# A change to a kernel

A Trainium2 kernel in Tile for eight cores. Each change is traced through the code before it is run; then its result is given, and at the end why.

## The inputs

From the reference program:

~~~python
D_MODEL = 1024
BATCH = 1
SEQ = 1024
DEPTH = 1
N_MIXERS = 2
FNET_GROUPS = 8
FNET_GROUP_DIM = D_MODEL // FNET_GROUPS
DIFF_HEADS = 8
DK = D_MODEL // (2 * DIFF_HEADS)
DV = 2 * DK
QK_WIDTH = DIFF_HEADS * 2 * DK
V_WIDTH = DIFF_HEADS * DV
Q_BLOCK = 128
ALIBI_MAX_BIAS = 8.0
D_FF = 2816
CONV_WIDTH = 3
LN_EPS = 1e-5
ALPHA = (2.0 * DEPTH) ** 0.25
BETA = (8.0 * DEPTH) ** -0.25
kernel_name = "hybrid_fnet_diffattn_encoder"
_drawn_inputs = setup_float32
def setup_float32(seed: int = 0) -> dict:
    key = jax.random.key(0)
    keys = iter(jax.random.split(key, 64))
    def nrm(shape, scale):
        return jax.random.normal(next(keys), shape, jnp.float32) * scale
    def gain(n):
        return 1.0 + nrm((n,), 0.02)
    d = {}
    d["x"] = nrm((BATCH, SEQ, D_MODEL), 1.0)
    d["c"] = nrm((BATCH, D_MODEL), 1.0)
    def ada(prefix):
        d[prefix + "ada_w"] = nrm((D_MODEL, 6 * D_MODEL), 0.5 * D_MODEL ** -0.5)
        d[prefix + "ada_b"] = nrm((6 * D_MODEL,), 0.01)
    def ln(name):
        d[name + "_g"] = gain(D_MODEL)
        d[name + "_b"] = nrm((D_MODEL,), 0.01)
    def ffn(prefix):
        d[prefix + "ffn_w_up"] = nrm((D_MODEL, 2 * D_FF), BETA * D_MODEL ** -0.5)
        d[prefix + "ffn_conv_w"] = nrm((CONV_WIDTH, 2 * D_FF), CONV_WIDTH ** -0.5)
        d[prefix + "ffn_conv_b"] = nrm((2 * D_FF,), 0.01)
        d[prefix + "ffn_w_down"] = nrm((D_FF, D_MODEL), BETA * D_FF ** -0.5)
    ada("l0_")
    d["l0_fnet_w_out"] = nrm((D_MODEL, D_MODEL), BETA * D_MODEL ** -0.5)
    ln("l0_ln_mix")
    ffn("l0_")
    ln("l0_ln_ffn")
    ada("l1_")
    w_qk = nrm((D_MODEL, 2 * QK_WIDTH), D_MODEL ** -0.5)
    w_v = nrm((D_MODEL, V_WIDTH), BETA * D_MODEL ** -0.5)
    d["l1_attn_w_in"] = jnp.concatenate([w_qk, w_v], axis=1)
    d["l1_attn_lambda_q1"] = nrm((DK,), 0.1)
    d["l1_attn_lambda_k1"] = nrm((DK,), 0.1)
    d["l1_attn_lambda_q2"] = nrm((DK,), 0.1)
    d["l1_attn_lambda_k2"] = nrm((DK,), 0.1)
    d["l1_attn_subln_g"] = gain(DV)
    d["l1_attn_w_out"] = nrm((V_WIDTH, D_MODEL), BETA * V_WIDTH ** -0.5)
    ln("l1_ln_mix")
    ffn("l1_")
    ln("l1_ln_ffn")
    return d
def setup_float32(seed=0):
    import zlib
    import numpy as np
    out = dict(_drawn_inputs(seed))
    spreads = {}
    factors = {'l0_ada_b': 8.0,
     'l0_ln_mix_g': 7.338,
     'l0_ln_mix_b': 14.852,
     'l0_ffn_conv_b': 64.0,
     'l0_ln_ffn_g': 8.004,
     'l0_ln_ffn_b': 16.336,
     'l0_ffn_w_up': 3.813,
     'l0_ffn_conv_w': 3.782,
     'l0_ffn_w_down': 3.751}
    for name, (base, spread) in spreads.items():
        noise = np.random.default_rng([zlib.crc32(name.encode()), seed]).standard_normal(out[name].shape)
        drawn = base * np.exp(spread * noise) if base else spread * noise
        out[name] = __import__('jax').numpy.asarray(drawn.astype(out[name].dtype))
    for name, factor in factors.items():
        out[name] = (out[name] * factor).astype(out[name].dtype)
    return out
def setup_inputs():
    return {k: jnp.asarray(v).astype(jnp.bfloat16) for k, v in setup_float32(0).items()}
~~~

## The kernel

This version passes the check below.

~~~python
import math
import numpy as np
import ml_dtypes
import concourse.bass as bass
from concourse import mybir
from concourse.libnrt import (
    TRN2_NUM_CORES_PER_NODE,
    PhysicalAddress,
    get_dma_mask_from_physical,
    logical_to_physical_core_id,
)
BF = mybir.dt.bfloat16
F32 = mybir.dt.float32
AF = mybir.ActivationFunctionType
OP = mybir.AluOpType
MESH = ("core_a", "core_b", "hbm")
G8 = [list(range(8))]
D = 1024
FF = 2816
FS = FF // 8
CH = [(0, 128), (128, 128)]
EPS = 1e-5
ALPHA = 2.0 ** 0.25
def input_shard_spec():
    return {"x": (None, MESH, None), "l0_ada_b": (None,)}
def _tables():
    s = np.arange(256)[:, None]
    m = np.arange(128)[None, :]
    ang = lambda k: 2 * np.pi * ((s * k) % 1024) / 1024
    blocks = []
    for r in (1, 3, 0, 2):
        c, sn = np.cos(ang(4 * m + r)), np.sin(ang(4 * m + r))
        if r == 0:
            sn[:, 0] = np.cos(ang(np.array([[512]])))[:, 0]
        blocks += [c, sn]
    seq = np.stack(blocks, axis=1).reshape(2, 128, 8, 128).transpose(1, 0, 2, 3)
    d = np.arange(128)
    a2 = 2 * np.pi * ((d[:, None] * d[None, :]) % 128) / 128
    norm = 1.0 / math.sqrt(1024 * 128)
    ch = np.concatenate([np.cos(a2) * norm, -np.sin(a2) * norm, np.sin(a2) * norm, np.eye(128)], axis=1)
    bf = ml_dtypes.bfloat16
    return np.ascontiguousarray(seq).astype(bf), ch.astype(bf)
def kernel(tc, ins, outs):
    nc = tc.nc
    seq_np, ch_np = _tables()
    seq_d = nc.inline_tensor(seq_np, name="dft_seq")
    ch_d = nc.inline_tensor(ch_np, name="dft_ch")
    NOSYNC = mybir.DependencyInfo(mybir.DependencyClass.NoSync, mybir.DependencyReason.DATA)
    SYNC = mybir.DependencyInfo(mybir.DependencyClass.Sync, mybir.DependencyReason.DATA)
    ET = mybir.EngineType
    with tc.sbuf_pool(name="sb", bufs=1) as p, tc.psum_pool(name="ps", bufs=1) as pp:
        T = lambda shape, dt, name, tag=None: p.tile(shape, dt, name=name, tag=tag or name)
        P = lambda shape, bank, name, dt=F32: pp.tile(shape, dt, name=name, tag=name, offset=bank * 2048)
        last = [None]
        after = [None]
        def load(out, in_):
            i = nc.sync.dma_start(out=out, in_=in_).ins
            if last[0] is not None:
                tc.add_manual_dep(i, last[0].name, NOSYNC, reason="load order")
            if after[0] is not None:
                tc.add_manual_dep(i, after[0].name, SYNC, reason="load start")
                after[0] = None
            last[0] = i
            return i
        hx = T([128, 8, 128], BF, "hx")
        fr = T([128, 8, 128], BF, "fr")
        ma = [T([128, 8, 3], F32, f"ma{i}") for i in range(2)]
        hall = [[T([128, 8, n, 64], BF, f"hall{a}{j}") for j, n in enumerate((2, 2, 4))] for a in range(2)]
        gr = [T([128, 8, 128], BF, f"gr{t}") for t in range(2)] + [T([128, 6, 128], BF, "gr2")]
        al = T([128, 4, 8, 256], BF, "al")
        def main(cc):
            sems = iter(cc.sems)
            def send(out, src, pattern, kind, **sizes):
                s = next(sems)
                inc = cc.remote_dma_broadcast_einops(out, src, remote_sem=s, **{kind: pattern}, sizes=sizes or None)
                return lambda: cc.wait_inc(s, inc, acquire=[out])
            A2A = ("R p S f -> S p R f", "rearrange")
            AG = ("R p f -> S p R f", "repeat")
            x = T([128, D], BF, "x")
            for h in range(2):
                nc.scalar.dma_start(out=x[:, h * 512:(h + 1) * 512], in_=ins["x"][0, :, h * 512:(h + 1) * 512])
            c8 = T([8, 128], BF, "c8")
            nc.scalar.dma_start(out=c8[:], in_=ins["c"][0].rearrange("(k p) -> k p", p=128))
            chm = T([128, 512], BF, "chm")
            nc.scalar.dma_start(out=chm[:], in_=ch_d[:, :])
            cd, ident = chm[:, 0:128], chm[:, 384:512]
            seq = T([128, 2, 8, 128], BF, "seq")
            eps_t = T([128, 2], F32, "eps_t")
            nc.vector.memset(eps_t[:, 0:1], EPS)
            nc.vector.memset(eps_t[:, 1:2], EPS / (ALPHA * ALPHA))
            warm = T([128, 2], F32, "warm")
            nc.scalar.activation(out=warm[:, 0:1], in_=eps_t[:, 0:1], func=AF.Sqrt)
            pid = nc.sync.partition_id()
            vpid = nc.vector.partition_id()
            ada = ins["l0_ada_w"].rearrange("(k p) n -> p k n", p=128)
            adb = ins["l0_ada_b"]
            aw = {}
            ab = [T([128, 3], BF, f"ab{i}") for i in range(2)]
            def load_ada(i, between=None):
                aw[i] = T([128, 8, 384], BF, f"aw{i}", tag="aw")
                for h in range(2):
                    if h and between:
                        load_gm(between)
                    load(aw[i][:, 4 * h:4 * h + 4], ada[:, 4 * h:4 * h + 4, bass.ds(pid * 384 + i * 3072, 384)])
                load(ab[i][:], adb[bass.ds(pid * 384 + i * 3072, 384)].rearrange("(q p) -> p q", p=128))
            load_ada(0)
            load(seq[:, :, 0:2], seq_d[:, :, 0:2])
            dz = T([128, 512], BF, "dz")
            nc.vector.memset(dz[:], 0.0)
            def spin(n, bank, rhs=None):
                if n == 0:
                    return
                t = P([128, 512], bank, f"spin{len(spins)}")
                spins.append(t)
                for _ in range(n):
                    nc.tensor.matmul(t[:], dz[:, 0:128], dz[:] if rhs is None else rhs, start=True, stop=True)
            spins = []
            spin(11, 7)
            st = T([128, 2, 6], F32, "st0")
            for h in range(2):
                nc.vector.bn_stats(out=st[:, h, :], in_=x[:, h * 512:(h + 1) * 512])
            mv0 = T([128, 2], F32, "mv0")
            rs0 = T([128, 1], F32, "rs0")
            nc.vector.bn_aggr(out=mv0[:], in_=st[:])
            nc.scalar.activation(out=rs0[:], in_=mv0[:, 1:2], func=AF.Sqrt, bias=eps_t[:, 0:1])
            nc.vector.reciprocal(out=rs0[:], in_=rs0[:])
            hn = T([128, D], BF, "hn")
            hn_i = nc.vector.tensor_scalar(out=hn[:], in0=x[:], scalar1=mv0[:, 0:1], scalar2=rs0[:], op0=OP.subtract, op1=OP.mult).ins
            wait_hx = send(hx[:], hn[:].rearrange("p (s f) -> p s f", s=8), *A2A)
            s8 = T([8, 128], BF, "s8")
            nc.scalar.activation(out=s8[:], in_=c8[:], func=AF.Silu)
            cps = P([128, 8], 6, "cps", BF)
            nc.tensor.transpose(cps[:], s8[:], chm[0:8, 384:392])
            cs = T([128, 8], BF, "cs")
            nc.scalar.copy(out=cs[:], in_=cps[:])
            nc.scalar.activation(out=warm[:, 0:1], in_=eps_t[:, 0:1], func=AF.Sqrt)
            rotf = T([128, 256], F32, "rotf")
            nc.scalar.copy(out=rotf[:, 0:128], in_=ident)
            nc.scalar.copy(out=rotf[:, 128:256], in_=ident)
            rot = lambda lanes: rotf[:, lanes:lanes + 128]
            after[0] = hn_i
            load(seq[:, :, 2:4], seq_d[:, :, 2:4])
            load(seq[:, :, 4:8], seq_d[:, :, 4:8])
            wo = T([128, 8, D], BF, "wo")
            wod = ins["l0_fnet_w_out"].rearrange("(g p) n -> p g n", p=128)
            def load_wo(*parts):
                for g, h0, *h1 in parts:
                    c = slice(512 * h0, 512 * (h1[0] if h1 else h0 + 1))
                    load(wo[:, g, c], wod[:, g, c])
            load_wo((0, 0, 2), (1, 0))
            def ada_matmuls(i, bank):
                mps = P([128, 3], bank, f"mps{i}")
                for q in range(3):
                    for k in range(8):
                        nc.tensor.matmul(mps[:, q:q + 1], aw[i][:, k, q * 128:(q + 1) * 128], cs[:, k:k + 1], start=(k == 0), stop=(k == 7))
                return mps
            def ada_vectors(i, mps):
                mo = T([128, 3], F32, f"mo{i}")
                mo_i = nc.vector.tensor_tensor(out=mo[:], in0=mps[:], in1=ab[i][:], op=OP.add).ins
                return ma[i][:].rearrange("p r q -> p (r q)"), send(ma[i][:], mo[:], *AG), mo_i
            mps = ada_matmuls(0, 7)
            spin(2, 6)
            wait_hx()
            he = T([128, 4, 128], BF, "he")
            ho = T([128, 4, 128], BF, "ho")
            nb = T([128, 2, 128], BF, "nb")
            hee = T([128, 2, 128], BF, "hee")
            heo = T([128, 2, 128], BF, "heo")
            nc.vector.tensor_tensor(out=ho[:], in0=hx[:, 0:4], in1=hx[:, 4:8], op=OP.subtract)
            nc.vector.tensor_tensor(out=nb[:], in0=hx[:, 6:8], in1=hx[:, 2:4], op=OP.subtract)
            ma1, wait_ma1, mo_i = ada_vectors(0, mps)
            after[0] = mo_i
            load_wo((1, 1), (2, 0, 2), (3, 0, 2), (4, 0, 2), (5, 0))
            nc.vector.tensor_tensor(out=he[:], in0=hx[:, 0:4], in1=hx[:, 4:8], op=OP.add)
            nc.vector.tensor_tensor(out=hee[:], in0=he[:, 0:2], in1=he[:, 2:4], op=OP.add)
            nc.vector.tensor_tensor(out=heo[:], in0=he[:, 0:2], in1=he[:, 2:4], op=OP.subtract)
            a_, b_ = ho[:, 0:2], ho[:, 2:4]
            Pt = T([128, 514], BF, "Pt")
            Qt = T([128, 514], BF, "Qt")
            nc.gpsimd.memset(Qt[:, 0:514:512], 0.0)
            C1, S1, C3, S3, C0, S0, C2, S2 = range(8)
            plans = [
                ("po", 0, [[(a_, C1), (nb, S1)], [(a_, C3), (b_, S3)]]),
                ("qo", 1, [[(a_, S1), (b_, C1)], [(a_, S3), (nb, C3)]]),
                ("ee", 2, [[(hee, C0)], [(hee, S0)]]),
                ("eo", 3, [[(heo, C2)], [(heo, S2)]]),
            ]
            sc1 = T([128, 1], F32, "sc1")
            shv = T([128, 1], BF, "shv")
            chs = T([128, 384], BF, "chs")
            for nm, bank, groups in plans:
                ps = P([128, 2, 128], bank, nm)
                for q, terms in enumerate(groups):
                    mm = [(src, tb, i) for src, tb in terms for i in range(2)]
                    for n, (src, tb, i) in enumerate(mm):
                        nc.tensor.matmul(ps[:, q, :], src[:, i, :], seq[:, i, tb, :], start=(n == 0), stop=(n == len(mm) - 1))
                t4 = lambda t: t[:, 0:512].rearrange("p (m q) -> p q m", q=4)
                if nm == "po":
                    nc.scalar.copy(out=t4(Pt)[:, 1::2, :], in_=ps[:])
                elif nm == "qo":
                    nc.vector.tensor_copy(out=t4(Qt)[:, 1::2, :], in_=ps[:])
                elif nm == "ee":
                    nc.vector.tensor_copy(out=Pt[:, 0:512:4], in_=ps[:, 0, :])
                    nc.vector.tensor_copy(out=Pt[:, 512:513], in_=ps[:, 1, 0:1])
                    nc.vector.tensor_copy(out=Qt[:, 4:512:4], in_=ps[:, 1, 1:128])
                else:
                    nc.scalar.copy(out=Pt[:, 2:512:4], in_=ps[:, 0, :])
                    nc.scalar.copy(out=Qt[:, 2:512:4], in_=ps[:, 1, :])
            wait_ma1()
            nc.vector.tensor_scalar(out=sc1[:], in0=ma1[:, bass.ds(vpid + 8, 1)], scalar1=1.0, scalar2=None, op0=OP.add)
            nc.vector.tensor_scalar(out=shv[:], in0=ma1[:, bass.ds(vpid, 1)], scalar1=1024.0, scalar2=None, op0=OP.mult)
            nc.vector.tensor_scalar(out=chs[:], in0=chm[:, 0:384], scalar1=sc1[:], scalar2=None, op0=OP.mult)
            fT = T([128, D], BF, "fT")
            fq = [P([128, 256], bank, f"fq{j}") for j, bank in enumerate((4, 6, 5, 7))]
            cols = (slice(0, 256), slice(256, 512), slice(512, 256, -1), slice(256, 0, -1))
            for j, sl in enumerate(cols):
                nc.tensor.matmul(fq[j][:], chs[:, 0:128], Pt[:, sl], start=True, stop=False)
                if j == 0:
                    nc.tensor.matmul(fq[0][:, 0:1], cd, shv[:], start=False, stop=False)
            for j, sl in enumerate(cols):
                nc.tensor.matmul(fq[j][:], chs[:, 128:256] if j < 2 else chs[:, 256:384], Qt[:, sl], start=False, stop=True)
            for j in range(4):
                o = fT[:, 256 * j:256 * j + 256]
                if j % 2:
                    nc.scalar.copy(out=o, in_=fq[j][:])
                else:
                    ft_i = nc.vector.tensor_copy(out=o, in_=fq[j][:]).ins
            wait_fr = send(fr[:], fT[:].rearrange("p (s f) -> p s f", s=8), *A2A)
            def gate_columns(i, col):
                gc = T([128, 8], BF, f"gc{i}")
                nc.vector.tensor_scalar(out=gc[:], in0=col, scalar1=1.0 / ALPHA, scalar2=None, op0=OP.mult)
                return gc
            def gate_rows(i, gc, bank, parts):
                w, l = D // parts, 128 // parts
                ps = P([128, w], bank, f"gps{i}")
                for c in range(w // 128):
                    for h in range(parts):
                        k = h * (w // 128) + c
                        nc.tensor.matmul(ps[h * l:(h + 1) * l, c * 128:(c + 1) * 128], gc[:, k:k + 1].to_broadcast([128, l]), ident, start=True, stop=True)
                return ps
            gps = gate_rows(0, gate_columns(0, ma1[:, 16:24]), 6, 2)
            g1b = T([128, 512], BF, "g1b")
            nc.scalar.copy(out=g1b[:], in_=gps[:])
            spin(5, 0)
            xh = T([128, 2, 512], BF, "xh")
            gm = {nm: T([128, w], BF, nm) for nm, w in (("mix_g", 512), ("mix_b", 512), ("ffn_g", 256), ("ffn_b", 256))}
            def load_gm(nm):
                w = gm[nm].shape[1]
                l = w // 8
                load(gm[nm][:], ins["l0_ln_" + nm].rearrange("(h w) -> h w", w=w)[:, None, :].to_broadcast([D // w, l, w]))
            after[0] = ft_i
            load_wo((5, 1), (6, 0, 2), (7, 0, 2))
            for h in range(2):
                load(xh[h * 64:h * 64 + 64], ins["x"][0].rearrange("(a q) d -> q a d", q=64)[:, :, h * 512:(h + 1) * 512])
            load_ada(1, "mix_g")
            load_gm("mix_b")
            wu = T([128, 8, 2, FS], BF, "wu")
            wud = ins["l0_ffn_w_up"].rearrange("(k p) (h n) -> p k h n", p=128, h=2)
            KO = [0, 4, 1, 5, 2, 6, 3, 7]
            def load_wu(ks):
                for k in ks:
                    load(wu[:, k], wud[:, k, :, bass.ds(pid * FS, FS)])
            load_wu(KO[:4])
            same = T([128, 128], F32, "same")
            lane = T([128, 4, 6], F32, "lane")
            nc.vector.tensor_tensor(out=same[:], in0=rot(0), in1=rot(32), op=OP.add)
            nc.vector.tensor_tensor(out=same[:], in0=same[:], in1=rot(64), op=OP.add)
            nc.vector.tensor_tensor(out=same[:], in0=same[:], in1=rot(96), op=OP.add)
            nc.vector.memset(lane[:], 0.0)
            for j in range(4):
                nc.vector.memset(lane[32 * j:32 * j + 32, j, :], 1.0)
            wait_fr()
            yp = [P([128, 512], 4 + a, f"yp{a}") for a in range(2)]
            for a, gs in ((0, range(7)), (1, range(2)), (0, (7,)), (1, range(2, 8))):
                for g in gs:
                    for h in range(2):
                        nc.tensor.matmul(yp[a][h * 64:h * 64 + 64, :], fr[:, g, a * 64:a * 64 + 64], wo[:, g, h * 512:(h + 1) * 512], start=(g == 0), stop=(g == 7))
            ma2 = None
            sc2 = T([128, 8], F32, "sc2")
            cwf = T([128, 7, 4], F32, "cwf")
            h2 = [T([128, 8, 64], BF, f"h2{a}") for a in range(2)]
            x1 = [T([128, 512], BF, f"x1{a}") for a in range(2)]
            wait_h = [[None] * 3, [None] * 3]
            h2_i = [None, None]
            def front(a):
                bank = (6, 5)[a]
                tile = lambda nm, w=512, dt=BF: T([128, w], dt, f"{nm}a{a}")
                y, z, m, xn = (tile("res_" + c) for c in "yzmn")
                def means(nm, src, which):
                    s6, mv, rs = (tile(nm + c, w, F32) for c, w in (("s6", 6), ("mv", 2), ("rs", 1)))
                    sp = P([128, 2, 6], bank, f"{nm}sp{a}")
                    nc.vector.bn_stats(out=s6[:], in_=src)
                    yield
                    for h in range(2):
                        nc.tensor.matmul(sp[:, h, :], rot(64 * h), s6[:], start=True, stop=True)
                    yield
                    nc.vector.bn_aggr(out=mv[:], in_=sp[:])
                    nc.scalar.activation(out=rs[:], in_=mv[:, 1:2], func=AF.Sqrt, bias=eps_t[:, which:which + 1])
                    yield mv[:, 0:1], rs[:]
                if a:
                    yc = tile("res_c")
                    nc.scalar.copy(out=yc[:], in_=yp[a][:])
                    yield "c"
                    nc.vector.tensor_tensor(out=y[:], in0=yc[:], in1=g1b[:], op=OP.mult)
                else:
                    nc.vector.tensor_tensor(out=y[:], in0=yp[a][:], in1=g1b[:], op=OP.mult)
                yield "y"
                nc.vector.tensor_tensor(out=z[:], in0=y[:], in1=xh[:, a, :], op=OP.add)
                yield "z"
                for l, mr in zip("bsa", means("mz", z[:], 1)):
                    yield l
                mu, rs = mr
                nc.vector.scalar_tensor_tensor(out=m[:], in0=z[:], scalar=mu, in1=gm["mix_g"][:], op0=OP.subtract, op1=OP.mult)
                yield "m"
                nc.vector.reciprocal(out=rs, in_=rs)
                yield "r"
                nc.vector.scalar_tensor_tensor(out=x1[a][:], in0=m[:], scalar=rs, in1=gm["mix_b"][:], op0=OP.mult, op1=OP.add)
                yield "x"
                for l, mr in zip("BSA", means("mx", x1[a][:], 0)):
                    yield l
                mu, rs = mr
                nc.vector.reciprocal(out=rs, in_=rs)
                nc.vector.tensor_scalar(out=xn[:], in0=x1[a][:], scalar1=mu, scalar2=rs, op0=OP.subtract, op1=OP.mult)
                yield "N"
                tp = [P([128, 2, 128], (7, 3 + 2 * a)[e], f"tp{a}{e}", BF) for e in range(2)]
                for c in range(4):
                    nc.tensor.transpose(tp[c % 2][:, c // 2, :], xn[:, c * 128:(c + 1) * 128], ident)
                yield "T"
                for c in range(4):
                    for h in range(2):
                        k = c + 4 * h
                        src, dst = tp[c % 2][:, c // 2, h * 64:h * 64 + 64], h2[a][:, 2 * c + h, :]
                        if c % 2:
                            i = nc.scalar.activation(out=dst, in_=src, func=AF.Identity, scale=sc2[:, k:k + 1], bias=ma2[:, k:k + 1])
                        else:
                            i = nc.vector.tensor_scalar(out=dst, in0=src, scalar1=sc2[:, k:k + 1], scalar2=ma2[:, k:k + 1], op0=OP.mult, op1=OP.add)
                h2_i[a] = i.ins
                for j, (c, n) in enumerate(((0, 2), (2, 2), (4, 4))):
                    wait_h[a][j] = send(hall[a][j][:].rearrange("p r c q -> p r (c q)"), h2[a][:, c:c + n].rearrange("p c q -> p (c q)"), *AG)
                yield "H"
            def h_rows(a, k):
                c, h = k % 4, k // 4
                return hall[a][min(c, 2)][:, :, h + (2 if c == 3 else 0), :]
            us = {}
            x1p = [P([128, 2, 256], bank, f"x1p{a}") for a, bank in ((0, 6), (1, 4))]
            def quarter_rows(a):
                for b in range(2):
                    for j in range(4):
                        lane0 = 64 * (j // 2) + 32 * b
                        nc.tensor.matmul(x1p[a][32 * j:32 * j + 32, b, :], ident[:, lane0:lane0 + 32], x1[a][:, (j % 2) * 256:(j % 2) * 256 + 256], start=True, stop=True)
            def conv_columns():
                cwp = P([128, 7, 4], 1, "cwp", BF)
                for hf in range(2):
                    for c in range(2):
                        nc.tensor.transpose(cwp[:, hf * 3 + c, :], cv[:, hf, c * 128:c * 128 + 128], chm[0:4, 384:388])
                    for b in range(2):
                        nc.tensor.transpose(cwp[64 * b:64 * b + 64, hf * 3 + 2, :], cv[:, hf, 256:320], chm[0:4, 384:388])
                        l = 64 * (1 - hf) + 32 * b
                        nc.tensor.transpose(cwp[l:l + 32, 6, :], cv[:, hf, 320:352], chm[0:4, 384:388])
                return cwp
            edge = [T([128, 2, 10], BF, f"edge{i}") for i in range(3)]
            for e in edge:
                nc.vector.memset(e[:], 0.0)
            BLOCKS = {(0, 1): [(0, 8, 0)], (0, 0): [(0, 8, 2)], (1, 1): [(0, 4, 0), (4, 4, 1)], (1, 0): [(0, 4, 2), (4, 2, 3), (6, 2, 7)]}
            def open_up(t):
                for hf in (1, 0):
                    us[t, hf] = [P([128, n, 2, 64], bank, f"u{t}{hf}{r}") for r, n, bank in BLOCKS[t, hf]]
            def up(t, hf, part, r0, n, a, k):
                o = CH[t][0]
                b0 = r0 - BLOCKS[t, hf][part][0]
                nc.tensor.matmul(us[t, hf][part][:, b0:b0 + n, a, :], wu[:, k, hf, o:o + 128], h_rows(a, k)[:, r0:r0 + n], start=(a == 0 and k == 0), stop=(a == 1 and k == 7))
            FIRST = [(k, hf) for k in KO for hf in (1, 0)]
            def up_first(steps):
                for k, hf in steps:
                    for h in range(2):
                        up(0, hf, 0, 4 * h, 4, 0, k)
            ups = 0
            fronts = [front(0), front(1)]
            cv = T([4, 2, FS], BF, "cv")
            for word in ("0yzb 1c 1y 0s spin3 0am ada1 0r 0x mo1 0B spin4 1z 0S spin5 0A 0N 1b 0T mod2 0H 1s 1a gate2 spin5 1mrx 1B copies 1S up up up 1A 1N 1T up up up 1H up up up quarters").split():
                if word == "ada1":
                    mps = ada_matmuls(1, 1)
                elif word == "mo1":
                    ma2, wait_ma2, mo1_i = ada_vectors(1, mps)
                    after[0] = mo1_i
                    load(cv[0:3], ins["l0_ffn_conv_w"].rearrange("w (h f) -> w h f", h=2)[:, :, bass.ds(pid * FS, FS)])
                    load(cv[3:4], ins["l0_ffn_conv_b"][None, :].rearrange("w (h f) -> w h f", h=2)[:, :, bass.ds(pid * FS, FS)])
                    load_wu(KO[4:])
                elif word == "mod2":
                    wait_ma2()
                    nc.vector.tensor_scalar(out=sc2[:], in0=ma2[:, 8:16], scalar1=1.0, scalar2=None, op0=OP.add)
                    gc2 = gate_columns(1, ma2[:, 16:24])
                elif word == "gate2":
                    gps = gate_rows(1, gc2, 2, 4)
                    cwp = conv_columns()
                    quarter_rows(0)
                elif word == "copies":
                    g2b = T([128, 256], BF, "g2b")
                    nc.scalar.copy(out=g2b[:], in_=gps[:])
                    nc.scalar.copy(out=cwf[:], in_=cwp[:])
                elif word == "quarters":
                    quarter_rows(1)
                elif word == "up":
                    if not us:
                        open_up(0)
                        wait_h[0][0]()
                    elif ups in (4, 8):
                        wait_h[0][ups // 4]()
                    up_first(FIRST[ups:ups + 1])
                    ups += 1
                elif word[:4] == "spin":
                    spin(int(word[4:]), 0)
                else:
                    for l in word[1:]:
                        assert next(fronts[int(word[0])]) == l
            tc.keep_in_program_order(nc.gpsimd.memset(al[:], 0.0))
            nc.scalar.activation(out=warm[:, 1:2], in_=eps_t[:, 0:1], func=AF.Gelu)
            after[0] = h2_i[1]
            wd = T([128, 2, 8, D], BF, "wd")
            wd2 = T([128, 6, D], BF, "wd2")
            wds = ins["l0_ffn_w_down"].rearrange("(r f) n -> f r n", r=8)
            for t, (o, n) in enumerate(CH[:2]):
                for r in range(0, 8, 2):
                    load(wd[:, t, r:r + 2], wds[o:o + n, r:r + 2])
            wdr = ins["l0_ffn_w_down"].rearrange("(r g f) n -> r f g n", r=8, f=16)
            for r in range(8):
                load(wd2[16 * r:16 * r + 16], wdr[r][:, 16:22])
            load_gm("ffn_g")
            load_gm("ffn_b")
            x1q = T([128, 2, 2, 256], BF, "x1q")
            wait_g = {}
            up_first(FIRST[ups:])
            for hf in (1, 0):
                for j, ks in enumerate((KO[:2], KO[2:4], KO[4:])):
                    if hf:
                        wait_h[1][j]()
                    for k in ks:
                        for h in range(2):
                            up(0, hf, 0, 4 * h, 4, 1, k)
            for a in range(2):
                nc.vector.tensor_copy(out=x1q[:, a], in_=x1p[a][:])
            A2A_G = "R (i f) S q -> S (R f) i q", "rearrange"
            f_, v_, gl_, ga_ = {}, {}, {}, {}
            def conv(t, hf):
                us_ = [u[:].rearrange("p r a q -> p (r a q)") for u in us[t, hf]]
                ff = T([128, D], F32, f"f{t}{hf}", tag=f"f{hf}" if t == 0 else f"f1{hf}")
                vv = v_[t, hf] = T([128, D], BF, f"v{t}{hf}", tag=f"v{t}{hf}")
                w = lambda i: cwf[:, hf * 3 + t, i:i + 1]
                def stt(out, u, i, add):
                    nc.vector.scalar_tensor_tensor(out=out, in0=u, scalar=w(i), in1=add, op0=OP.mult, op1=OP.add)
                c0 = 0
                for h, u in enumerate(us_):
                    m = u.shape[1]
                    c1 = c0 + m
                    nc.scalar.activation(out=ff[:, c0:c1], in_=u, func=AF.Identity, scale=w(1), bias=w(3))
                    yield
                    stt(ff[:, c0 + 1:c1], u[:, 0:m - 1], 0, ff[:, c0 + 1:c1])
                    if h:
                        before = us_[h - 1]
                        stt(ff[:, c0:c0 + 1], before[:, before.shape[1] - 1:], 0, ff[:, c0:c0 + 1])
                        stt(vv[:, c0 - 1:c0], u[:, 0:1], 2, ff[:, c0 - 1:c0])
                    stt(vv[:, c0:c1 - 1], u[:, 1:m], 2, ff[:, c0:c1 - 1])
                    c0 = c1
                    yield
                nc.vector.tensor_copy(out=vv[:, D - 1:D], in_=ff[:, D - 1:D])
                yield
            half = lambda nm, tag, dt=BF: T([128, D], dt, nm, tag=tag)[:, 0:512].rearrange("p (r q) -> p r q", q=64)
            ALL = slice(0, 8)
            uz, uy1, uy0 = (P([128, 8, 64], 4 + i, "u" + nm) for i, nm in enumerate(("z", "y1", "y0")))
            es = P([128, 3, 2, 8], 7, "es")
            def up_rest(u, hf, a, l, o, n, k):
                nc.tensor.matmul(u[l:l + n], wu[:, k, hf, o:o + n], h_rows(a, k), start=(k == 0), stop=(k == 7))
            def edge_conv(x, u, ci, swap, nm, f, vtag):
                w = lambda i: cwf[:, ci, i:i + 1]
                e = edge[x]
                ef = e[:].rearrange("p a b -> p (a b)")
                nc.scalar.copy(out=e[:, :, 0:8], in_=u[:, :, 0:64:63].rearrange("p r q -> p q r"))
                nc.scalar.activation(out=f, in_=u[:], func=AF.Identity, scale=w(1), bias=w(3))
                yield
                for l in range(0, 128, swap):
                    a = (l // swap) % 2
                    src = l + swap - 2 * swap * a
                    mv = ef[:, a:a + 18].rearrange("p (x y) -> p x y", y=9)[:, :, 0:8]
                    nc.tensor.matmul(es[l:l + swap, x], ident[:, src:src + swap], mv, start=True, stop=True)
                yield
                v = half("v" + nm, vtag)
                stt = lambda out, u, i, add: nc.vector.scalar_tensor_tensor(out=out, in0=u, scalar=w(i), in1=add, op0=OP.mult, op1=OP.add)
                stt(f[:, :, 1:64], u[:, :, 0:63], 0, f[:, :, 1:64])
                yield v
                stt(f[:, :, 0], es[:, x, 1], 0, f[:, :, 0])
                stt(v[:, :, 0:63], u[:, :, 1:64], 2, f[:, :, 0:63])
                stt(v[:, :, 63], es[:, x, 0], 2, f[:, :, 63])
                yield
            for hf in (1, 0):
                for _ in conv(0, hf):
                    pass
            for k in KO:
                for hf in range(2):
                    for a in range(2):
                        up_rest(uz, hf, a, 64 * (1 - hf) + 32 * a, 320, 32, k)
            for u, hf in ((uy1, 1), (uy0, 0)):
                for k in KO:
                    for a in range(2):
                        up_rest(u, hf, a, 64 * a, 256, 64, k)
            fzy = T([128, D], F32, "fzy0", tag="f1")[:].rearrange("p (x r q) -> p x r q", x=2, q=64)
            cz = edge_conv(0, uz, 6, 32, "z", fzy[:, 0], "v11")
            cy1 = edge_conv(1, uy1, 5, 64, "y1", half("fy1", "f0", F32), "v10")
            cy0 = edge_conv(2, uy0, 2, 64, "y0", fzy[:, 1], "v01")
            next(cz)
            gl0 = T([128, D], BF, "glu0", tag="gl0")
            ga0 = T([128, D], BF, "ga0")
            nc.scalar.activation(out=gl0[:], in_=v_[0, 1][:], func=AF.Gelu)
            nc.gpsimd.tensor_tensor(out=ga0[:], in0=gl0[:], in1=v_[0, 0][:], op=OP.mult)
            wait_g[0] = send(gr[0][:], ga0[:].rearrange("p (s f) -> p s f", s=8), *A2A)
            open_up(1)
            def up_one(hf, part, ks):
                r0, n, _ = BLOCKS[1, hf][part]
                for k in ks:
                    for a in range(2):
                        up(1, hf, part, r0, n, a, k)
            up_one(1, 0, KO[:4])
            next(cy1)
            next(cy0)
            for c in (cz, cy1, cy0):
                next(c)
            up_one(1, 0, KO[4:])
            up_one(1, 1, KO)
            for part in range(3):
                up_one(0, part, KO)
            vz, vy1, vy0 = (next(c) for c in (cz, cy1, cy0))
            glz, gly = half("glz", "gl1"), half("gly", "gl0")
            next(cz)
            nc.scalar.activation(out=glz[64:128], in_=vz[0:64], func=AF.Gelu)
            next(cy1)
            next(cy0)
            c11 = conv(1, 1)
            next(c11)
            nc.scalar.activation(out=gly, in_=vy1, func=AF.Gelu)
            gaz = T([128, 8, 64], BF, "gaz")
            gay = T([128, 8, 64], BF, "gay")
            nc.gpsimd.tensor_tensor(out=gaz[64:128], in0=glz[64:128], in1=vz[64:128], op=OP.mult)
            nc.gpsimd.tensor_tensor(out=gay[:], in0=gly, in1=vy0, op=OP.mult)
            wait_z = [send(gr[2][:, 4:6, 64 * a:64 * a + 64], gaz[64 + 32 * a:96 + 32 * a], *A2A_G, f=16) for a in range(2)]
            wait_z += [send(gr[2][:, 0:4, 64 * a:64 * a + 64], gay[64 * a:64 * a + 64], *A2A_G, f=16) for a in range(2)]
            wait_g[2] = lambda: [w() for w in wait_z]
            c10 = conv(1, 0)
            next(c11)
            next(c11)
            next(c10)
            for _ in c11:
                pass
            gl1 = T([128, D], BF, "glu1", tag="gl1")
            ga1 = T([128, D], BF, "ga1")
            next(c10)
            next(c10)
            nc.scalar.activation(out=gl1[:], in_=v_[1, 1][:], func=AF.Gelu)
            nc.gpsimd.tensor_tensor(out=ga1[:, 0:510], in0=gl1[:, 0:510], in1=v_[1, 0][:, 0:510], op=OP.mult)
            next(c10)
            next(c10)
            nc.vector.tensor_tensor(out=ga1[:, 510:766], in0=gl1[:, 510:766], in1=v_[1, 0][:, 510:766], op=OP.mult)
            next(c10)
            next(c10)
            nc.vector.tensor_tensor(out=ga1[:, 766:D], in0=gl1[:, 766:D], in1=v_[1, 0][:, 766:D], op=OP.mult)
            wait_g[1] = send(gr[1][:], ga1[:].rearrange("p (s f) -> p s f", s=8), *A2A)
            nc.scalar.activation(out=warm[:, 0:1], in_=eps_t[:, 0:1], func=AF.Sqrt)
            y2 = [P([128, 256], 4 + i, f"y2{i}") for i in range(4)]
            def down(i, t):
                for r in range(8 if t < 2 else 6):
                    w = wd[:, t, r] if t < 2 else wd2[:, r]
                    for j in range(4):
                        nc.tensor.matmul(y2[i][32 * j:32 * j + 32, :], gr[t][:, r, 32 * i:32 * i + 32], w[:, 256 * j:256 * j + 256], start=(t == 0 and r == 0), stop=(t == 1 and r == 7))
            fin = T([128, 4, 256], BF, "fin")
            def back_chain(i):
                t = f"b{i}"
                y, z, m = (T([128, 256], BF, f"res_{c}b{i}") for c in "yzm")
                s6, s24 = T([128, 6], F32, "s6" + t), T([128, 4, 6], F32, "s24" + t)
                sp = P([128, 4, 6], i, "sp" + t)
                mv, rs = T([128, 2], F32, "mv" + t), T([128, 1], F32, "rs" + t)
                flat = lambda x: x[:].rearrange("p a b -> p (a b)")
                nc.vector.tensor_tensor(out=y[:], in0=y2[i][:], in1=g2b[:], op=OP.mult)
                yield
                nc.vector.tensor_tensor(out=z[:], in0=y[:], in1=x1q[:, i // 2, i % 2], op=OP.add)
                yield
                nc.vector.bn_stats(out=s6[:], in_=z[:])
                yield
                nc.vector.tensor_tensor(out=s24[:], in0=s6[:, None, :].to_broadcast([128, 4, 6]), in1=lane[:], op=OP.mult)
                yield
                nc.tensor.matmul(flat(sp), same[:], flat(s24), start=True, stop=True)
                yield
                nc.vector.bn_aggr(out=mv[:], in_=sp[:])
                nc.scalar.activation(out=rs[:], in_=mv[:, 1:2], func=AF.Sqrt, bias=eps_t[:, 1:2])
                yield
                nc.vector.scalar_tensor_tensor(out=m[:], in0=z[:], scalar=mv[:, 0:1], in1=gm["ffn_g"][:], op0=OP.subtract, op1=OP.mult)
                yield
                nc.vector.reciprocal(out=rs[:], in_=rs[:])
                yield
                nc.vector.scalar_tensor_tensor(out=fin[:, i], in0=m[:], scalar=rs[:], in1=gm["ffn_b"][:], op0=OP.mult, op1=OP.add)
                yield
            back = [back_chain(i) for i in range(4)]
            wait_g[0]()
            wait_g[2]()
            for i in range(2):
                down(i, 0)
                down(i, 2)
            down(2, 0)
            wait_g[1]()
            for piece in ((0, 1), (1, 1), (2, 2), "00000", (2, 1), "1101011", (3, 0), (3, 2), (3, 1), "002121121223232323323333"):
                if isinstance(piece, tuple):
                    down(*piece)
                else:
                    for i in piece:
                        next(back[int(i)], None)
            return fin
        shared = [hx, fr, *ma, *hall[0], *hall[1], *gr]
        with tc.manual_schedule(engines={ET.PE, ET.DVE, ET.Activation}):
            with tc.collective(replica_groups=G8, shared_outs=[s[:] for s in shared], sems=16) as cc:
                fin = main(cc)
        NODE = TRN2_NUM_CORES_PER_NODE
        with tc.collective(replica_groups=G8, shared_outs=[al[:]], sems=4) as cc:
            for i in range(4):
                for arm in tc.SwitchCoreId([ET.Pool], n=4 * NODE):
                    rank = arm.logical % 8
                    base = arm.logical % NODE - rank
                    phys = [logical_to_physical_core_id(base + r, arm.node_id_4, trn_type="TRN2") for r in range(8)]
                    assert phys[rank] == arm.pa.phys
                    mask = [get_dma_mask_from_physical(q, phys[0]) for q in phys]
                    pa = PhysicalAddress.from_phys(phys[0])
                    cc.remote_dma(al[:, i, rank, :], fin[:, i, :], remote_sem=cc.sems[i], pid=pa.pnc, routing_id=pa.rid, dma_engine_mask=mask[rank])
                    if not rank:
                        cc.wait_inc(cc.sems[i], sum(bin(m).count("1") for m in mask), acquire=[al[:, i]])
        ov = outs[0][0].rearrange("(r i q) (j c) -> i j q r c", i=4, q=32, j=4)
        for i in range(4):
            for j in range(4):
                lanes = slice(32 * j, 32 * j + 32)
                nc.sync.dma_start(out=ov[i][j], in_=al[lanes, i])
~~~

## The check

Each version is built for the chip and then run in the instruction-level simulator with its race detector on. The run must end, and the outputs must be finite and agree with the reference within bounds. A version can fail by a data race, a semaphore race, a deadlock, NaN or inf, wrong values, a read of memory that it has not written, or a refusal by the build. The simulator fills memory that was never written with NaN and refuses most reads of bytes that still belong to an earlier tile. Tile gives a tile its slot at its first write; tiles of one tag take their slots in the order in which the code first writes them, while other ready work may be reordered; a deadlock over slots is found when the kernel is built.

## Change 1, to the kernel above

~~~diff
--- before.py
+++ after.py
@@ -152,11 +152,16 @@
                 mps = P([128, 3], bank, f"mps{i}")
                 for q in range(3):
                     for k in range(8):
-                        nc.tensor.matmul(mps[:, q:q + 1], aw[i][:, k, q * 128:(q + 1) * 128], cs[:, k:k + 1], start=(k == 0), stop=(k == 7))
+                        nc.tensor.matmul(mps[:, q:q + 1], aw[i][:, k, q * 128:(q + 1) * 128], cs[:, k:k + 1], start=(k == 0), stop=(i == 0 and k == 7))
+                    if i:
+                        nc.tensor.matmul(mps[:, q:q + 1], ident, ab[i][:, q:q + 1], start=False, stop=True)
                 return mps
             def ada_vectors(i, mps):
                 mo = T([128, 3], F32, f"mo{i}")
-                mo_i = nc.vector.tensor_tensor(out=mo[:], in0=mps[:], in1=ab[i][:], op=OP.add).ins
+                if i:
+                    mo_i = nc.scalar.copy(out=mo[:], in_=mps[:]).ins
+                else:
+                    mo_i = nc.vector.tensor_tensor(out=mo[:], in0=mps[:], in1=ab[i][:], op=OP.add).ins
                 return ma[i][:].rearrange("p r q -> p (r q)"), send(ma[i][:], mo[:], *AG), mo_i
             mps = ada_matmuls(0, 7)
             spin(2, 6)
@@ -252,6 +257,9 @@
             load_wo((5, 1), (6, 0, 2), (7, 0, 2))
             for h in range(2):
                 load(xh[h * 64:h * 64 + 64], ins["x"][0].rearrange("(a q) d -> q a d", q=64)[:, :, h * 512:(h + 1) * 512])
+            cv = T([4, 2, FS], BF, "cv")
+            load(cv[0:3], ins["l0_ffn_conv_w"].rearrange("w (h f) -> w h f", h=2)[:, :, bass.ds(pid * FS, FS)])
+            load(cv[3:4], ins["l0_ffn_conv_b"][None, :].rearrange("w (h f) -> w h f", h=2)[:, :, bass.ds(pid * FS, FS)])
             load_ada(1, "mix_g")
             load_gm("mix_b")
             wu = T([128, 8, 2, FS], BF, "wu")
@@ -305,7 +313,7 @@
                 else:
                     nc.vector.tensor_tensor(out=y[:], in0=yp[a][:], in1=g1b[:], op=OP.mult)
                 yield "y"
-                nc.vector.tensor_tensor(out=z[:], in0=y[:], in1=xh[:, a, :], op=OP.add)
+                (nc.gpsimd if a else nc.vector).tensor_tensor(out=z[:], in0=y[:], in1=xh[:, a, :], op=OP.add)
                 yield "z"
                 for l, mr in zip("bsa", means("mz", z[:], 1)):
                     yield l
@@ -349,7 +357,7 @@
                         lane0 = 64 * (j // 2) + 32 * b
                         nc.tensor.matmul(x1p[a][32 * j:32 * j + 32, b, :], ident[:, lane0:lane0 + 32], x1[a][:, (j % 2) * 256:(j % 2) * 256 + 256], start=True, stop=True)
             def conv_columns():
-                cwp = P([128, 7, 4], 1, "cwp", BF)
+                cwp = P([128, 7, 4], 4, "cwp", BF)
                 for hf in range(2):
                     for c in range(2):
                         nc.tensor.transpose(cwp[:, hf * 3 + c, :], cv[:, hf, c * 128:c * 128 + 128], chm[0:4, 384:388])
@@ -376,30 +384,27 @@
                         up(0, hf, 0, 4 * h, 4, 0, k)
             ups = 0
             fronts = [front(0), front(1)]
-            cv = T([4, 2, FS], BF, "cv")
-            for word in ("0yzb 1c 1y 0s spin3 0am ada1 0r 0x mo1 0B spin4 1z 0S spin5 0A 0N 1b 0T mod2 0H 1s 1a gate2 spin5 1mrx 1B copies 1S up up up 1A 1N 1T up up up 1H up up up quarters").split():
+            for word in ("0yzb 1c 1y 0s spin3 1z 0am ada1 mo1 0r 0x 0B spin4 0S 1b 1s spin2 0A 1a 0N 1m 0T mod2 0H gate2 copies 1r 1x 1B spin5 up up 1S up up up 1A 1N up up 1T 1H quarters").split():
                 if word == "ada1":
                     mps = ada_matmuls(1, 1)
                 elif word == "mo1":
                     ma2, wait_ma2, mo1_i = ada_vectors(1, mps)
                     after[0] = mo1_i
-                    load(cv[0:3], ins["l0_ffn_conv_w"].rearrange("w (h f) -> w h f", h=2)[:, :, bass.ds(pid * FS, FS)])
-                    load(cv[3:4], ins["l0_ffn_conv_b"][None, :].rearrange("w (h f) -> w h f", h=2)[:, :, bass.ds(pid * FS, FS)])
                     load_wu(KO[4:])
                 elif word == "mod2":
                     wait_ma2()
                     nc.vector.tensor_scalar(out=sc2[:], in0=ma2[:, 8:16], scalar1=1.0, scalar2=None, op0=OP.add)
                     gc2 = gate_columns(1, ma2[:, 16:24])
                 elif word == "gate2":
-                    gps = gate_rows(1, gc2, 2, 4)
+                    gps = gate_rows(1, gc2, 6, 4)
                     cwp = conv_columns()
-                    quarter_rows(0)
                 elif word == "copies":
                     g2b = T([128, 256], BF, "g2b")
                     nc.scalar.copy(out=g2b[:], in_=gps[:])
                     nc.scalar.copy(out=cwf[:], in_=cwp[:])
                 elif word == "quarters":
                     quarter_rows(1)
+                    quarter_rows(0)
                 elif word == "up":
                     if not us:
                         open_up(0)
~~~

### Trace

1. The hunks, in order.
   - `ada_matmuls`: for `i=1`, each column q of `mps1` (bank 1) gains a ninth matmul that adds `ab[1][:, q:q+1]` through `ident`. `stop` moves to it.
   - `ada_vectors`: for `i=1`, `mo1` is written by a ScalarE copy of `mps1`, so `mo1_i` is a ScalarE instruction.
   - `cv` is allocated and loaded before `load_ada(1, "mix_g")`. Its old tile line and loads go.
   - `front`: for a=1, z is added on GpSimd.
   - `cwp` moves from bank 1 to bank 4.
   - The word list is reordered, with 7 `up` words instead of 9. `gps1` moves from bank 2 to bank 6. `quarter_rows(0)` moves from `gate2` to `quarters`, after `quarter_rows(1)`.

2. Bias matmul. The operands are `ident` [128,128] bf16 and `ab[1][:, q:q+1]` [128,1] bf16, both in SBUF, and the output is one fp32 column of `mps1`. Column 0 runs k=0 with start, k=1..7 adding, then the identity adding `ab`; columns 1 and 2 follow in the same way. Does the start of column 1 damage column 0? The Trainium skill's PSUM page says `first_mm` clears bits over the bank but not data. Column 0 has finished its ninth matmul by then, so no later add depends on its bits. For i=0, `stop=(i == 0 and k == 7)` is unchanged. `ab[1]` is written by the last load of `load_ada(1, ...)`, placed before `ada1`. This closes.

3. ScalarE copy. `mps1` is PSUM fp32 and `mo1` is SBUF fp32, which ScalarE may read and write. Without a bias add here, the value equals the old sum because the matmul already included it. The send of `mo1` and `after[0] = mo1_i` still follow its creation. This closes.

4. `cv`. The loads write `cv[0:3]` and `cv[3:4]`, which are all four rows, before `conv_columns` reads them. `pid` exists by then. The load chain gains two entries before `aw1`. `aw1` shares the tag `aw` with `aw0`, whose last reader `ada_matmuls(0, 7)` is much earlier, so no cycle arises. The first consumer of `after[0] = mo1_i` is now `load_wu(KO[4:])`, and nothing needed for `mo1` sits behind it in the chain: `aw1`, `ab1` and `cv` come earlier. This closes.

5. GpSimd z. `y`, `xh[:, 1, :]` and `z` are all bf16 tiles in SBUF, so the rule against GpSimd touching PSUM is not met. VectorE writes `y` and reads `z` in `bn_stats`. Pool is outside the `manual_schedule` set, but Tile still makes the dependencies on `y` and `z`. The later al memset touches other bytes. This closes.

6. Generator labels. Front 0 yields y z b s a m r x B S A N T H, and the words give `0yzb`, `0s`, `0am`, `0r`, `0x`, `0B`, `0S`, `0A`, `0N`, `0T`, `0H`. Front 1 yields c y z b s a m r x B S A N T H, and the words give `1c 1y 1z 1b 1s 1a 1m 1r 1x 1B 1S 1A 1N 1T 1H`. Every assert holds. `ma2` is bound at `mo1`, and `mod2` waits and writes `sc2` before `0H`; both precede the reads in T→H.

7. PSUM banks along the new list.
   - Bank 6: `gps0` was copied into `g1b`; then `mzsp0` (0s, read at 0a), `mxsp0` (0S, read at 0A), `gps1` (`gate2`, read at `copies`) and `x1p0` (`quarters`). Each use follows the last read of the one before.
   - Bank 4: `yp0` is read at `0y`, `cwp` is written at `gate2` and read at `copies`, `x1p1` is written at `quarters`. `uz` comes after the `x1q` copies.
   - Bank 5: `yp1` is read by `1c`, then `mzsp1`, `mxsp1` and `tp11` follow in order.
   - Banks 0–1 hold `u01` (8·2·64·4 = 4096 bytes) and banks 2–3 hold `u00`. Before the first `up`, the spins in bank 0, `mps1` in bank 1 (read at `mo1`) and `tp01` in bank 3 (read at `0H`) have all been issued.
   
   No program-order cycle appears.

8. The removed `up` words carry waits: `wait_h[0][0]()` runs at the first `up`, and `elif ups in (4, 8): wait_h[0][ups // 4]()` runs the others. Does each wait still run? The new list has `up up`, then `up up up`, then `up up`, so `ups` at entry is 0,1 | 2,3,4 | 5,6 and ends at 7.
   - ups=0: `open_up(0)` and `wait_h[0][0]()`.
   - ups=4: `wait_h[0][1]()`.
   - ups=8: never reached inside a word. The old list had 3+3+3=9 words, so its last one entered at 8 and ran `wait_h[0][2]()`.

9. Is that wait made elsewhere? After the loop, `up_first(FIRST[ups:])` is `up_first(FIRST[7:])`, and `up_first` contains only matmuls. The next waits are `wait_h[1][j]()`, for the other half, and they come afterwards. No other printed line calls `wait_h[0][2]`.

10. Which bytes does it guard? `FIRST` lists KO=[0,4,1,5,2,6,3,7] with two hf each. Index 7 is (5,0): c=1, so `hall[0][1]`, already waited for. Index 8 is (2,1): c=2, and `h_rows(0, 2)` gives `hall[0][min(2,2)]` = `hall[0][2]`, row h=0. Indices 8..15 (k=2,6,3,7) all read `hall[0][2]`. Those bytes are written by the eight cores' remote DMAs issued at `0H` with j=2, on their own semaphore.

11. Could another wait order those writes? The waits for j=0 and j=1 use other entries of `cc.sems`. The Trainium skill's DMA page says two DMAs are not ordered by sharing an engine or queue, and that the full increment of the completion semaphore is what shows the data has landed. So TensorE's eight index steps of reads, 16 matmuls, have nothing ordering them after peers' writes to `hall[0][2]`. Timing may let the bytes land in time, since 1r through 1H lie between `0H` and the reads, so NaN or stale bytes are not certain; the missing order is.

12. Weighing. The arithmetic, operands, banks and labels of the other hunks close. The fault is the dropped `wait_h[0][2]()`: remote writes of `hall[0][2]` against TensorE reads in `up_first(FIRST[7:])`, unordered on every schedule. The race detector should report a data race. A read of unwritten memory is a lesser possibility if the bytes arrive late. A builder complaint about an unwaited increment cannot be judged from the printed lines.

Verdict before the run: it fails with a data race (chance of passing: 4 in 100).

### Result

The version failed with a data race.

~~~text
concourse.bass_interp.WorkerRaceCondition: Worker process crashed during simulation: 1 (exit code 1), 2 (exit code 1), 3 (exit code 1), 4 (exit code 1), 5 (exit code 1), 6 (exit code 1), 7 (exit code 1)
Worker 1 raised bass_rust.RaceCondition: Multi-core race on hall02_106: prior op issued by core 0, current op issued by core 0 (detected on core 0)
READ(hall02_106) without proper synchronization with prior op WRITE(hall02_106) that updates collective_6_88 to 2, but this READ only waited on collective_6_88 >= 0.
Prior Instruction I-510 :  PL RemoteDMABroadcastHostgenTriggerAnt wait:S[Activation_88]>=22 out=[dt.bfloat16@hall02_106_set:[[2048, 128], [1, 2048]]] in=[dt.bfloat16@h20_384_set+256:[[512, 128], [1, 256]]] contiguous_bytes=512 remote_sem=107 remote_sem_name=collective_6_88 local_sem_update=SyncUpdate(sync_type='semaphore', id=132, ant_name='DMAHOSTGEN3_88', update_mode='sem-add-imm', update_value=16, update_reg=None) src_stride_d=0 src_stride_i=262144 src_stride_j=0 dst_stride_s=512 dst_stride_i=262144 dst_stride_j=0 dim_i=128 dim_j=1 dst_shared=False cce=0 cce_dtype=0 replica_group_size=8 por [cut]
Current Instruction I-631 :  PE Matmult wait:S[DMAHOSTGEN3_88]>=32 out=[dt.float32@u010_549_set:[[1024, 128], [128, 4], [1, 64]]] in=[dt.bfloat16@hall02_106_set:[[2048, 128], [256, 4], [1, 64]], dt.bfloat16@wu_332_set+1760:[[5632, 128], [1, 128]]] start_tensor_calc=False stop_tensor_calc=False tile_size=(128, 128) tile_position=(0, 0) ldweights=False  layer=timed_kernel
Prior Instruction Traceback:
File "kernel.py", line 622, in kernel
fin = main(cc)
File "kernel.py", line 420, in main
assert next(fronts[int(word[0])]) == l
File "kernel.py", line 347, in front
wait_h[a][j] = send(hall[a][j][:].rearrange("p r c q -> p r (c q)"), h2[a][:, c:c + n].rearrange("p c q -> p (c q)"), *AG)
File "kernel.py", line 75, in send
inc = cc.remote_dma_broadcast_ein
~~~

## Trying a fix

Steps 8 to 11 found this: WRITE I-510 fills hall02_106 and raises collective_6_88 to 2; READ I-631 is the matmul of index 8 into u010_549, with collective_6_88 >= 0. The dropped wait_h[0][2]() belongs before the remaining steps.

~~~diff
--- before.py
+++ after.py
@@ -435,4 +435,5 @@
             x1q = T([128, 2, 2, 256], BF, "x1q")
             wait_g = {}
+            wait_h[0][2]()
             up_first(FIRST[ups:])
             for hf in (1, 0):
~~~

The wait declares the full count for hall[0][2] before all of its readers, indices 8 to 15 and the later k=2, 6, 3, 7 reads. Index 7 reads hall[0][1] and is not held. Its sends were issued at 0H, so no cycle arises, and no tile or bank is added. The remaining risk is a second fault after I-631 in the moved bank 4 and bank 6 tiles or the GpSimd add; their order by the code is sound. Chance of passing: 90 in 100.

The patched version passed the check.

The run confirms that one declaration before `up_first(FIRST[ups:])` cures the fault, and that no second fault lay behind it in this check; the patched version was not run on a chip. The patch adds no order beyond the missing one, since index 7 reads `hall[0][1]`, and gives up no part of the change. The `quarters` branch would also do. No run tested the other hunks alone.

## Why change 1 failed

The rule is that `wait_inc`, as called here, declares the coming count, and later accesses of the acquired buffer wait for it. With no call on `wait_h[0][2]`, reads of `hall[0][2]` do not wait for the count that the remote writes raise. The local wait in the message, `S[DMAHOSTGEN3_88]>=32`, does not stand in for it. Before the change, the ninth `up` word entered at 8, so `elif ups in (4, 8):` made that call.

On a chip the matmuls could read `hall[0][2]` before the peers' rows land and give wrong sums. The Trainium skill's DMA page makes the full completion count the sign that data has landed. Chip behaviour was not run.

The trace in hindsight. Step 8 decided it, by counting 2+3+2 `up` words against the old nine; steps 9 and 10 then ruled out another wait and named the first unguarded read. These three hold. The result settles step 12's doubts: the detector reports the missing order itself, and neither NaN nor a builder refusal came first. Step 12's unwritten read would have been the same fault, not a second one, and the patched version, with the wait restored, does not have it.

To carry over. When a schedule list is shortened and waits are triggered by a counter value inside its loop, run the counter to its last entry and check that every trigger value is still reached, or that the remainder after the loop makes the wait itself.
